# Last gate tile split into two token halves, with the gate, embedding, residual and final-scale steps pipelined per half on TensorE, ScalarE and VectorE

A Trainium2 kernel in raw Bass, reviewed for correctness before it was run.

## The reference

~~~python
import jax, jax.numpy as jnp
from jax import lax
import numpy as np
D_MODEL = 2048
BATCH = 1
SEQ = 512
DEPTH = 1
HEAD_DIM = 64
D_RWKV = 1024
D_FOX = D_MODEL - D_RWKV
H_RWKV = D_RWKV // HEAD_DIM
H_FOX = D_FOX // HEAD_DIM
D_DECAY_LORA = 64
D_AAA_LORA = 64
D_GATE_LORA = 160
D_FF = 4 * D_MODEL
D_PLE = 256
Q_BLOCK = 128
NORM_EPS = 1e-6
GN_EPS = 64e-5
N_SHIFT = 3 * D_RWKV + D_DECAY_LORA + D_AAA_LORA + D_GATE_LORA
D_IN = N_SHIFT + 3 * D_FOX + H_FOX
RWKV_SPLITS = [D_RWKV, 2 * D_RWKV, 3 * D_RWKV, 3 * D_RWKV + D_DECAY_LORA, 3 * D_RWKV + D_DECAY_LORA + D_AAA_LORA]
FOX_SPLITS = [D_FOX, 2 * D_FOX, 3 * D_FOX]
kernel_name = "hybrid_rwkv7_fox_parallel_heads"
def rmsnorm(x, g):
    xf = x.astype(jnp.float32)
    y = xf * lax.rsqrt(jnp.mean(xf * xf, axis=-1, keepdims=True) + NORM_EPS)
    return (y * g.astype(jnp.float32)).astype(x.dtype)
def rwkv7_mixer(z, w0, w2, a0, a2, g2, k_k, k_a, r_k, gn_w, gn_b):
    B, S, _ = z.shape
    f32 = jnp.float32
    r, k, v, xw, xa, xg = jnp.split(z, RWKV_SPLITS, axis=-1)
    w_log = -jax.nn.softplus(-(w0 + jnp.tanh(xw) @ w2)) - 0.5
    decay = jnp.exp(-jnp.exp(w_log.astype(f32)))
    a = jax.nn.sigmoid(a0 + xa @ a2)
    g = jax.nn.sigmoid(xg) @ g2
    def heads(t):
        return t.reshape(B, S, H_RWKV, HEAD_DIM).astype(f32)
    kk = heads(k * k_k)
    kk = kk / jnp.maximum(jnp.sqrt(jnp.sum(kk * kk, axis=-1, keepdims=True)), 1e-12)
    k = k * (1.0 + (a - 1.0) * k_a)
    r_h, k_h, v_h, w_h, a_h = heads(r), heads(k), heads(v), heads(decay), heads(a)
    def step(state, inp):
        r_t, w_t, k_t, v_t, kk_t, a_t = inp
        sa = jnp.einsum('bhvk,bhk->bhv', state, -kk_t)
        state = (state * w_t[:, :, None, :]
                 + sa[..., None] * (kk_t * a_t)[:, :, None, :]
                 + v_t[..., None] * k_t[:, :, None, :])
        y_t = jnp.einsum('bhvk,bhk->bhv', state, r_t)
        return state, y_t
    xs = tuple(jnp.moveaxis(t, 1, 0) for t in (r_h, w_h, k_h, v_h, kk, a_h))
    state0 = jnp.zeros((B, H_RWKV, HEAD_DIM, HEAD_DIM), f32)
    _, y = lax.scan(step, state0, xs)
    y = jnp.moveaxis(y, 0, 1)
    mu = jnp.mean(y, axis=-1, keepdims=True)
    var = jnp.mean(jnp.square(y - mu), axis=-1, keepdims=True)
    y = ((y - mu) * lax.rsqrt(var + GN_EPS)).reshape(B, S, D_RWKV)
    y = y * gn_w.astype(f32) + gn_b.astype(f32)
    bonus = jnp.sum(r_h * k_h * r_k.astype(f32), axis=-1, keepdims=True) * v_h
    y = y + bonus.reshape(B, S, D_RWKV)
    return (y * g.astype(f32)).astype(z.dtype)
def fox_mixer(q, k, v, f_logit, q_norm, k_norm):
    B, S, _ = q.shape
    nb = S // Q_BLOCK
    f32 = jnp.float32
    def heads(t):
        return t.reshape(B, S, H_FOX, HEAD_DIM).transpose(0, 2, 1, 3)
    qh = rmsnorm(heads(q), q_norm)
    kh = rmsnorm(heads(k), k_norm)
    vh = heads(v)
    log_f = jax.nn.log_sigmoid(f_logit.astype(f32))
    c = jnp.cumsum(log_f, axis=1).transpose(0, 2, 1)
    scale = HEAD_DIM ** -0.5
    qb = qh.reshape(B, H_FOX, nb, Q_BLOCK, HEAD_DIM).transpose(2, 0, 1, 3, 4)
    cb = c.reshape(B, H_FOX, nb, Q_BLOCK).transpose(2, 0, 1, 3)
    pos_q = jnp.arange(S, dtype=jnp.int32).reshape(nb, Q_BLOCK)
    pos_k = jnp.arange(S, dtype=jnp.int32)
    def block(args):
        q_blk, c_blk, pq = args
        logits = jnp.einsum('bhqd,bhkd->bhqk', q_blk, kh).astype(f32) * scale
        logits = logits + (c_blk[..., None] - c[:, :, None, :])
        logits = jnp.where(pq[:, None] >= pos_k[None, :], logits, -jnp.inf)
        probs = jax.nn.softmax(logits, axis=-1)
        return jnp.einsum('bhqk,bhkd->bhqd', probs.astype(vh.dtype), vh)
    o = lax.map(block, (qb, cb, pos_q))
    return o.transpose(1, 0, 3, 2, 4).reshape(B, S, D_FOX)
def setup_inputs(seed: int = 0) -> dict:
    key = jax.random.key(seed)
    ks = jax.random.split(key, 32)
    f32 = jnp.float32
    def nrm(k, shape, scale):
        return jax.random.normal(k, shape, f32) * scale
    L = DEPTH
    return {
        "x": nrm(ks[0], (BATCH, SEQ, D_MODEL), 1.0),
        "p": nrm(ks[1], (DEPTH, BATCH, SEQ, D_PLE), 1.0),
        "norm_mix": 1.0 + nrm(ks[2], (L, D_MODEL), 0.02),
        "w_in": nrm(ks[3], (L, D_MODEL, D_IN), D_MODEL ** -0.5),
        "mu_shift": 0.5 + nrm(ks[4], (L, N_SHIFT), 0.1),
        "w0": nrm(ks[5], (L, D_RWKV), 0.5),
        "w2": nrm(ks[6], (L, D_DECAY_LORA, D_RWKV), D_DECAY_LORA ** -0.5),
        "a0": nrm(ks[7], (L, D_RWKV), 0.1),
        "a2": nrm(ks[8], (L, D_AAA_LORA, D_RWKV), D_AAA_LORA ** -0.5),
        "g2": nrm(ks[9], (L, D_GATE_LORA, D_RWKV), D_GATE_LORA ** -0.5),
        "k_k": 0.85 + nrm(ks[10], (L, D_RWKV), 0.02),
        "k_a": 1.0 + nrm(ks[11], (L, D_RWKV), 0.02),
        "r_k": nrm(ks[12], (L, H_RWKV, HEAD_DIM), 0.1),
        "gn_w": 1.0 + nrm(ks[13], (L, D_RWKV), 0.02),
        "gn_b": nrm(ks[14], (L, D_RWKV), 0.02),
        "b_f": 3.0 + nrm(ks[15], (L, H_FOX), 1.0),
        "q_norm": 1.0 + nrm(ks[16], (L, HEAD_DIM), 0.02),
        "k_norm": 1.0 + nrm(ks[17], (L, HEAD_DIM), 0.02),
        "w_out": nrm(ks[18], (L, D_MODEL, D_MODEL), D_MODEL ** -0.5),
        "norm_mlp": 1.0 + nrm(ks[19], (L, D_MODEL), 0.02),
        "w_ff1": nrm(ks[20], (L, D_MODEL, D_FF), D_MODEL ** -0.5),
        "w_ff2": nrm(ks[21], (L, D_FF, D_MODEL), D_FF ** -0.5),
        "norm_ple": 1.0 + nrm(ks[22], (L, D_MODEL), 0.02),
        "w_ple_gate": nrm(ks[23], (L, D_MODEL, D_MODEL), D_MODEL ** -0.5),
        "w_ple_proj": nrm(ks[24], (L, D_PLE, D_MODEL), D_PLE ** -0.5),
        "norm_final": 1.0 + nrm(ks[25], (D_MODEL,), 0.02),
    }
def reference(x, p, norm_mix, w_in, mu_shift, w0, w2, a0, a2, g2, k_k, k_a, r_k, gn_w, gn_b,
              b_f, q_norm, k_norm, w_out, norm_mlp, w_ff1, w_ff2, norm_ple, w_ple_gate,
              w_ple_proj, norm_final):
    h = x
    for i in range(DEPTH):
        u = rmsnorm(h, norm_mix[i])
        z = u @ w_in[i]
        z_rw, z_fox = z[..., :N_SHIFT], z[..., N_SHIFT:]
        z_prev = jnp.pad(z_rw, ((0, 0), (1, 0), (0, 0)))[:, :-1]
        z_rw = z_rw + (z_prev - z_rw) * mu_shift[i]
        y_rw = rwkv7_mixer(z_rw, w0[i], w2[i], a0[i], a2[i], g2[i], k_k[i], k_a[i], r_k[i],
                           gn_w[i], gn_b[i])
        fq, fk, fv, ff = jnp.split(z_fox, FOX_SPLITS, axis=-1)
        y_fox = fox_mixer(fq, fk, fv, ff + b_f[i], q_norm[i], k_norm[i])
        h = h + jnp.concatenate([y_rw, y_fox], axis=-1) @ w_out[i]
        u = rmsnorm(h, norm_mlp[i])
        h = h + jnp.square(jax.nn.relu(u @ w_ff1[i])) @ w_ff2[i]
        gate = jax.nn.sigmoid(rmsnorm(h, norm_ple[i]) @ w_ple_gate[i])
        h = h + gate * (p[i] @ w_ple_proj[i])
    return rmsnorm(h, norm_final)
_drawn_inputs = setup_inputs
def setup_inputs(seed=0):
    import zlib
    import numpy as np
    out = dict(_drawn_inputs(seed))
    spreads = {}
    factors = {'norm_mix': 3.358,
     'a0': 2.994,
     'k_k': 200.0,
     'k_a': 5.58,
     'gn_w': 58.112,
     'gn_b': 62.768,
     'q_norm': 32.492,
     'k_norm': 37.654,
     'norm_mlp': 11.604,
     'norm_ple': 200.0,
     'norm_final': 20.369,
     'p': 8.0,
     'w_ple_gate': 8.0,
     'w_ple_proj': 8.0}
    for name, (base, spread) in spreads.items():
        noise = np.random.default_rng([zlib.crc32(name.encode()), seed]).standard_normal(out[name].shape)
        drawn = base * np.exp(spread * noise) if base else spread * noise
        out[name] = __import__('jax').numpy.asarray(drawn.astype(out[name].dtype))
    for name, factor in factors.items():
        out[name] = (out[name] * factor).astype(out[name].dtype)
    return out
~~~

## The kernel before

This version passed the check below.

Parts that the change does not touch are left out, as marked.

~~~python
import numpy as np
from contextlib import ExitStack
import concourse.bass as bass
from concourse import mybir
F32 = mybir.dt.float32
F32R = mybir.dt.float32r
ALU = mybir.AluOpType
ACT = mybir.ActivationFunctionType
AX = mybir.AxisListType
P = 128
D = 2048
T = 512
KT = D // P
HD = 64
DR = 1024
NPAIR = DR // P
FF = 4 * D
FG = FF // D
DPLE = 256
C = 64
NC = T // C
N_SHIFT = 3 * DR + 64 + 64 + 160
EPS = 1e-6
GN_EPS = 64e-5
UK = KT // 2
NEG = -1e30
Z_TILES = 50
Z_PAIR = 6
Z_COLUMNS = (DR, N_SHIFT, N_SHIFT + DR, N_SHIFT + 2 * DR, 0, 2 * DR)
Z_LEAD = 3
DECAY = float(np.exp(-0.5))
C_ID, C_ONE, C_MASK, C_LVT, C_LVL = 0, 128, 256, 384, 448
C_BLK, C_HEAD, C_CAUS = 832, 960, 974
C_EYE2, C_ROW = 1102, 1166
C_LOW = C_ROW + 3
C_SEL = C_ROW + 4
C_RESET = C_SEL + 32
C_SPREAD = C_RESET + T
C_COLS = C_SPREAD + 4 * P
def constants():
    c = np.zeros((P, C_COLS), np.float32)
    p = np.arange(P)
    j = p % C
    t = np.arange(C)
    c[:, C_ID:C_ID + P] = np.eye(P)
    c[:, C_ONE:C_ONE + P] = 1.0
    c[:, C_MASK:C_MASK + C] = t[None, :] > j[:, None]
    c[:, C_MASK + C:C_MASK + 2 * C] = t[None, :] >= j[:, None]
    for n in range(6):
        b = 1 << n
        c[:, C_LVL + n * C:C_LVL + (n + 1) * C] = (
            (j[:, None] // (2 * b) == t[None, :] // (2 * b)) & (j[:, None] % (2 * b) < b) & (t[None, :] % (2 * b) >= b))
    c[:, C_BLK:C_BLK + P] = (p[:, None] // HD == p[None, :] // HD) / HD
    c[:, C_HEAD + 6:C_HEAD + 8] = p[:, None] // HD == np.arange(2)[None, :]
    c[0:32, C_ROW] = 1.0
    c[32:, C_ROW] = 1.0 / HD
    c[0:32, C_ROW + 1] = 1e-24
    c[32:, C_ROW + 2] = EPS
    c[:, C_LOW] = np.where(p % 32 < 8, 0.0, -1.0)
    for n in (0, 8):
        c[:, C_SEL + n:C_SEL + n + 2] = p[:, None] // HD == np.arange(2)[None, :]
    c[:, C_EYE2:C_EYE2 + C] = t[None, :] == j[:, None]
    c[:, C_LVT:C_LVT + C] = (j[:, None] == t[None, :] + 1) & (j[:, None] % 2 == 1)
    c[:, C_CAUS:C_CAUS + P] = np.where(p[:, None] >= p[None, :], 0.0, NEG)
    for s in range(4):
        c[:, C_SPREAD + s * P:C_SPREAD + (s + 1) * P] = (p[:, None] // 32 == s) & (p[:, None] % 32 < 16) & (p[:, None] % 8 == p[None, :] // HD)
    c[:, C_RESET:C_RESET + T] = np.arange(T)[None, :] % C != 0
    return c
def build(nc, x, p, norm_mix, w_in, mu_shift, w0, w2, a0, a2, g2, k_k, k_a, r_k, gn_w, gn_b, b_f, q_norm,
          k_norm, w_out, norm_mlp, w_ff1, w_ff2, norm_ple, w_ple_gate, w_ple_proj, norm_final, consts, out):
    ctx = ExitStack()
    sems = {}
    def sg(name):
        if name not in sems:
            sems[name] = ctx.enter_context(nc.semaphore(name))
        return sems[name]
    def sb(name, shape, where, dt=F32):
        n = 4
        for s in shape[1:]:
            n *= s
        t = nc.alloc_sbuf_tensor_at(name, shape, dt, offset=where[0])
        where[0] += (n + 63) // 64 * 64
        return t
    top = [(nc.sbuf_base + 63) // 64 * 64]
    a_hi = sb("a_hi", [P, KT, T], top, F32R)
    a_lo = sb("a_lo", [P, KT, T], top, F32R)
    arena = top[0]
    b_hi = sb("b_hi", [P, KT, T], top, F32R)
    b_lo = sb("b_lo", [P, KT, T], top, F32R)
    arena_h = top[0]
    h = sb("h", [P, KT, T], top)
    h_end = top[0]
    w_raw = sb("w_raw", [P, 2, UK, P], top)
    w_hi = sb("w_hi", [P, 2, UK, P], top, F32R)
    w_lo = sb("w_lo", [P, 2, UK, P], top, F32R)
    rstd = sb("rstd", [P, T], top)
    row_at = [top[0]]
    sumsq = sb("sumsq", [P, T], top)
    sq = sb("sq", [P, 2, T], top)
    ev = sb("ev", [P, 2, T], top)
    row_mix = sb("row_mix", [P, T], row_at, F32R)
# ... lines 102 to 106 left out
    assert top[0] <= nc.sbuf_usable_end, (top[0], nc.sbuf_usable_end)
    def const(c, n, parts=slice(0, P)):
        return cst[parts, c:c + n]
    ident, ones, eye2 = const(C_ID, P), const(C_ONE, P), const(C_EYE2, C)
    acc = [nc.alloc_psum_tensor(f"acc{i}", [P, T], F32) for i in range(2)]
    bank = [nc.alloc_psum_tensor(f"bank{i}", [P, T], F32) for i in range(6)]
    def dram(name, shape):
        return nc.dram_tensor(name, shape, F32, kind="Internal").ap()
# ... lines 115 to 129 left out
    N_PAR = len(rows) + 4 + 1 + 4
    def pc(name, i=0):
        return par[:, bass.ds(col[name] + i, 1)]
    def flat(a):
# ... lines 134 to 221 left out
    H = NPAIR // 2
# ... lines 223 to 244 left out
    assert at[0] <= arena_h
    assert at[0] <= h_end - 3 * 2048 - 256 - 2048, (at[0], h_end)
    NB = 4
    H_X = KT // NB
    squares = [sq[:, 0, :], sq[:, 1, :], ev[:, 0, :], ev[:, 1, :]]
    at = [(nc.sbuf_base + 63) // 64 * 64]
    p_in = sb("p_in", [P, T // P, DPLE], at)
    p_hi = sb("p_hi", [P, 2, T], at, F32R)
    p_lo = sb("p_lo", [P, 2, T], at, F32R)
    pw = sb("pw", [P, 2, 2, P], at)
    pw_hi = sb("pw_hi", [P, 2, 2, P], at, F32R)
    pw_lo = sb("pw_lo", [P, 2, 2, P], at, F32R)
    p_t = sb("p_t", [P, 2, T], at)
    gt = sb("gt", [P, 2, T], at)
    ot = sb("ot", [P, KT, T], at)
    token_rstd = sb("token_rstd", [P, T // P], at)
    assert at[0] <= arena
    hrt = sb("hrt", [P, T], top)
    qs = sb("qs", [P, 1], top)
    assert top[0] <= nc.sbuf_usable_end, (top[0], nc.sbuf_usable_end)
    Z_ODD = 2
    M_OUT = Z_TILES
    M_FF = M_OUT + KT
    M_GATE = M_FF + FG * 2 * KT
    turn_banks = [bank[2], bank[4], bank[5], acc[0], bank[0], acc[1], bank[1]]
    logit_banks = [[bank[2][:, 0:P], bank[2][:, P:3 * P], bank[3][:, 0:3 * P], bank[4][:, :]],
                   [bank[1][:, 0:P], bank[0][:, 0:2 * P], bank[1][:, P:], bank[5][:, :]]]
    prob_banks = [[bank[2][:, :], bank[3][:, P:], bank[4][:, 0:2 * P], bank[3][:, 0:P]],
                  [bank[0][:, :], bank[5][:, P:], bank[1][:, 0:2 * P], bank[5][:, 0:P]]]
    last_prob_banks = [prob_banks[0][0:2] + [acc[0][:, 0:2 * P], bank[3][:, 0:P]],
                       [bank[0][:, :], bank[1][:, P:], bank[2][:, 0:2 * P], bank[1][:, 0:P]]]
    prts = [prt, pr[:, 0, :, :]]
    with nc.Block() as block:
        @block.sync
        def _(sp):
            def unit(slot, src, n):
                sp.wait_ge(sg("w_split"), n + 1)
                sp.dma_start(w_raw[:, slot, :, :], src).then_inc(sg(f"w_landed{slot}"), 16)
            def stream(view, row, column, m, tiles, outer=0):
                with sp.Fori(0, tiles // 2) as i:
                    for b in range(2):
                        for s in range(2):
                            unit(s, view[:, row + s * UK:row + (s + 1) * UK, bass.ds(i * (2 * P) + (column + b * P), P)],
                                 i * 4 + outer + Z_ODD + 2 * m + 2 * b + s)
            sp.dma_start(cst[:, :], consts[:, 0:C_RESET]).then_inc(sg("first_landed"), 16)
            sp.wait_ge(sg("cleared"), 1)
            def row_pair(name, a, n):
                return prow[col[name]:col[name] + n, 0, :], flat(a).rearrange("a (n q) -> (a n) q", q=P)
            sp.dma_start(*row_pair(*rows[0])).then_inc(sg("first_landed"), 16)
# ... lines 294 to 315 left out
            def pair_units(i, m, t):
                for s in range(2):
                    sp.wait_ge(sg("w_split"), i * (2 * Z_PAIR) + (Z_ODD + 2 * m + s + 1))
                    sp.sem_inc(sg("waits_taken"), 1)
                    sp.dma_start(w_raw[:, s, :, :], w_in_v[:, s * UK:(s + 1) * UK, bass.ds(i * P + (Z_COLUMNS[t] + (m - 2) // Z_PAIR * P), P)]).then_inc(
                        sg(f"w_landed{s}"), 16)
            def load_pair(i):
                sp.wait_ge(sg("side_inputs_used"), i + 1)
                sp.sem_inc(sg("waits_taken"), 1)
                sp.dma_start(wa_in[0:64, :], w2[0, :, bass.ds(i * P, P)]).then_inc(sg("side_landed"), 16)
                sp.dma_start(wa_in[64:128, :], a2[0, :, bass.ds(i * P, P)]).then_inc(sg("side_landed"), 16)
# ... lines 327 to 352 left out
            sp.wait_ge(sg("ab_stored"), 16 * NPAIR + 32)
            sp.wait_ge(sg("unit_done"), 2 + Z_ODD + 2 * Z_TILES)
            def load_early(m):
                sp.dma_start(x_t[:, :, :, :], ab_d[:, m, 0:4:2, :, :]).then_inc(sg("early_landed"), 16)
# ... lines 357 to 436 left out
        def _(pe):
# ... lines 438 to 586 left out
            ROWS, TURNED = 0, 1
# ... lines 588 to 767 left out
            def half_tile(b, k0, u, beside=None, ready=None):
                pe.wait_ge(sg("w_split"), u + 3)
                for k in range(UK):
                    if ready:
# ... lines 772 to 776 left out
                    if k == UK - 1:
                        last.then_inc(sg("unit_done"), 1)
                    if beside and k % (UK // 2) == UK // 2 - 1:
                        beside(k // (UK // 2))
# ... lines 781 to 795 left out
            def gate(k):
                n = k % NB
                f = slice(k * P, (k + 1) * P)
                mm(bank[n][:, :], g2a[:, f], sga[:, :], start=False, stop=True).then_inc(sg("gates_done"), 1)
            def gates_begun(i):
                pe.wait_ge(sg("y_scaled"), NB * i + NB)
# ... lines 802 to 828 left out
            with pe.Fori(0, KT // 2) as i:
                for b in range(2):
                    pe.wait_ge(sg("half_taken"), KT - 1 + b)
                    pe.wait_ge(sg("acc_taken"), i * 2 + (M_OUT + b + 1))
                    half_tile(b, 0, i * 2 + (Z_ODD + 2 * M_OUT + KT + b))
            tiles(M_FF, 2, b_hi, b_lo, ready=2 * KT, beside=lambda u: spread_sumsq(1) if u == 1 else None)
            tiles(M_FF + 2, KT - 2, b_hi, b_lo)
            tiles(M_FF + KT, KT, a_hi, a_lo, ready=3 * KT)
            with pe.Fori(0, FG - 1) as g:
                tiles(M_FF + 2 * KT, KT, b_hi, b_lo, outer=g * (2 * KT))
                tiles(M_FF + 3 * KT, KT, a_hi, a_lo, ready=g * KT + 4 * KT, outer=g * (2 * KT))
            def prepare(u):
                if u == 1:
                    spread_sumsq(2)
                    pe.wait_ge(sg("p_landed"), 16)
                    for k in range(2):
                        for q in range(T // P):
                            last = nc.tensor.transpose(bank[k][:, q * P:(q + 1) * P], p_in[:, q, k * P:(k + 1) * P], ident)
                    last.then_inc(sg("p_transposed"), 1)
            def embed(i, b):
                pe.wait_ge(sg("p_split"), 1)
                pe.wait_ge(sg("ple_split"), 2 * i + b + 3)
                pe.wait_ge(sg("ple_taken"), 2 * i + b + 1)
                for k in range(2):
                    mm(bank[b][:, :], pw_hi[:, b, k, :], p_hi[:, k, :], start=k == 0, stop=False)
                    mm(bank[b][:, :], pw_hi[:, b, k, :], p_lo[:, k, :], start=False, stop=False)
                    last = mm(bank[b][:, :], pw_lo[:, b, k, :], p_hi[:, k, :], start=False, stop=k == 1)
                last.then_inc(sg("ple_done"), 1)
            tiles(M_GATE, 2, b_hi, b_lo, ready=(3 + FG) * KT, after=embed, beside=prepare)
            tiles(M_GATE + 2, KT - 2, b_hi, b_lo, after=lambda i, b: embed(i + 1, b))
            def turn_tokens(u):
                cb, q = u // 4, u % 4
                pe.wait_ge(sg("final_ready"), 4 * cb + 4)
                if u == 3:
                    pe.wait_ge(sg("acc_taken"), 1 + M_GATE + KT)
                if u == 4:
                    pe.wait_ge(sg("ple_taken"), 1 + KT)
                if u == 5:
                    pe.wait_ge(sg("acc_taken"), 2 + M_GATE + KT)
                if u == 6:
                    pe.wait_ge(sg("ple_taken"), 2 + KT)
                if u >= 7:
                    pe.wait_ge(sg("out_ready_odd" if u % 2 == 0 else "out_ready_even"), (u - 7) // 2 + 1)
                for j in range(4):
                    last = nc.tensor.transpose(turn_banks[u % 7][:, j * P:(j + 1) * P], h[:, 4 * cb + j, q * P:(q + 1) * P], ident)
                last.then_inc(sg("final_transposed"), 1)
            def sum_tokens(src, first):
                for q in range(T // P):
                    last = mm(bank[3][:, q:q + 1], src[:, q * P:(q + 1) * P], const(C_ONE, 1), start=first and q == 0, stop=not first, skip_group_check=True)
                return last
            for u in range(5):
                turn_tokens(u)
            pe.wait_ge(sg("squares_summed"), 1 + KT * 4)
            sum_tokens(sumsq, True)
            pe.wait_ge(sg("squares_ready"), 4 * KT)
            sum_tokens(sq[:, 1, :], False).then_inc(sg("sumsq_spread"), 1)
            for u in range(5, KT):
                turn_tokens(u)
        @block.scalar
        def _(act):
            act.sem_inc(sg("fox_taken"), 1)
            act.sem_inc(sg("fox_stored"), 16)
            act.sem_inc(sg("features_stored"), 32)
            act.sem_inc(sg("ab_stored"), 16)
            for s in range(2):
                act.sem_inc(sg(f"w_landed{s}"), 32)
            act.sem_inc(sg("w_hi_ready"), Z_ODD)
            A = nc.scalar.activation
            def settled():
                act.sem_inc(sg("waits_taken"), 1)
            def hi_unit(s, i, m, outer=0, a_turn=2):
                act.wait_ge(sg(f"w_landed{s}"), i * (16 * a_turn) + outer * 16 + 16 * (m + 3))
                act.wait_ge(sg("unit_done"), i * (2 * a_turn) + outer * 2 + (Z_ODD + 2 * m + s + 1))
                A(w_hi[:, s, :, :], w_raw[:, s, :, :], ACT.Copy).then_inc(sg("w_hi_ready"), 1)
            def next_units(i, m, outer=0, between=None):
                for s in range(2):
                    hi_unit(s, i, m + 1, outer)
                    if between and s == 0:
                        between()
            def fold(hi, gain, f, n, b, gains=True):
                act.wait_ge(sg("h_ready"), n + 1)
                if gains:
                    A(hi[:, bass.ds(f, 1), :], h[:, bass.ds(f, 1), :], ACT.Copy, scale=pc(gain, f)).then_inc(sg("operand_hi_ready"), 1)
                act.wait_ge(sg("squares_summed"), n + 1)
                settled()
                A(sq[:, b:b + 1, :], h[:, bass.ds(f, 1), :], ACT.Square).then_inc(sg("squares_ready"), 1)
            def root(n):
                act.wait_ge(sg("mean_square_ready"), n + 1)
# ... lines 917 to 920 left out
            for f in range(KT):
                act.wait_ge(sg("h_ready"), f + 1)
                A(a_hi[:, f, :], h[:, f, :], ACT.Copy, scale=pc("norm_mix", f)).then_inc(sg("operand_hi_ready"), 1)
                if f >= NB:
                    act.wait_ge(sg("x_squares_summed"), f // NB)
                A(squares[f % NB], h[:, f, :], ACT.Square).then_inc(sg("squares_ready"), 1)
                if f == 2:
                    act.wait_ge(sg("narrow_landed"), 32)
                    A(nw_hi[:, :, :], nw[:, :, :], ACT.Copy).then_inc(sg("narrow_hi_ready"), 1)
                if f == 9:
                    hi_unit(0, 0, 0)
# ... lines 932 to 950 left out
            def once(_, at):
                if at == 2:
                    act.wait_ge(sg("f_prepared"), 1)
                    A(f2[:, :], f2[:, :], ACT.Exp, scale=-1.0).then_inc(sg("f_exp"), 1)
                    act.wait_ge(sg("f_exp"), 1)
                    A(f2[:, :], f2[:, :], ACT.Ln, bias=cst[0:16, C_ONE:C_ONE + 1]).then_inc(sg("f_log"), 1)
# ... lines 957 to 965 left out
                if at == 6:
                    act.wait_ge(sg("lora_shifted"), 3)
                    A(sga[:, :], t2[:, :], ACT.Sigmoid)
                    A(spread_r[:, :, :], hrt[0:96, 0:3 * P].rearrange("p (s n) -> p s n", s=3), ACT.Copy)
                    A(sgb[:, :], ks[:, :], ACT.Sigmoid).then_inc(sg("lora_features_ready"), 1)
            def exps(i, k, rows=range(T // P)):
                for q in rows:
# ... lines 973 to 986 left out
            def square_qk(i):
                act.wait_ge(sg("qk_landed"), i * 32 + 32)
                for k, src in enumerate((qin, k_in)):
                    A(sq[:, k, :], src[:, :], ACT.Square).then_inc(sg("qk_squares_ready"), 1)
            def gate_decays(i):
                act.wait_ge(sg("lora_multiplied"), i + 1)
                settled()
                A(lw[:, :], bank[0][:, :], ACT.Sigmoid, bias=pc("w0", i)).then_inc(sg("sigmoids_ready"), 1)
                A(av[:, :], bank[1][:, :], ACT.Sigmoid, bias=pc("a0", i)).then_inc(sg("sigmoids_ready"), 1)
            def head_roots(i):
                act.wait_ge(sg("head_means_ready"), i + 1)
# ... lines 998 to 1152 left out
            def square(i):
                for n in range(NB):
                    act.wait_ge(sg("y_centred"), NB * i + n + 1)
                    A(squares[n], y_all[:, NB * i + n, :], ACT.Square).then_inc(sg("y_squares_ready"), 1)
            def roots(i):
                act.wait_ge(sg("head_means_ready"), NPAIR + i + 1)
                A(hrt[:, :], hrt[:, :], ACT.Sqrt).then_inc(sg("head_roots_ready"), 1)
            def affine(i):
                for n in range(NB):
                    act.wait_ge(sg("y_scaled"), NB * i + n + 1)
                    y = y_all[:, NB * i + n, :]
                    A(y, y, ACT.Identity, bias=pc("gn_b", NB * i + n), scale=pc("gn_w", NB * i + n)).then_inc(sg("y_affine"), 1)
            def y_hi(k):
                act.wait_ge(sg("y_finished"), k + 1)
# ... lines 1167 to 1182 left out
            def hidden(g):
                def body(i, b):
                    act.wait_ge(sg("relu_squared"), 2 * i + g * KT + (b + 1))
                    settled()
                    A(a_hi[:, bass.ds(2 * i + b, 1), :], sq[:, b:b + 1, :], ACT.Copy).then_inc(sg("operand_hi_ready"), 1)
                return body
            stage(M_FF, 2, body=hidden(0), between=lambda: root(1))
# ... lines 1190 to 1196 left out
            def prepare():
# ... lines 1198 to 1202 left out
                A(p_hi[:, :, :], p_t[:, :, :], ACT.Copy).then_inc(sg("p_hi_ready"), 1)
            def gated(i, b):
                act.wait_ge(sg("gate_scaled"), 2 * i + (b + 1))
                A(gt[:, b, :], ev[:, b, :], ACT.Sigmoid).then_inc(sg("gate_ready"), 1)
                fold(None, None, 2 * i + b, 2 * i + (b + 3 * KT), b, gains=False)
                f = bass.ds(2 * i + b, 1)
                A(h[:, f, :], h[:, f, :], ACT.Copy, scale=pc("norm_final", 2 * i + b)).then_inc(sg("final_ready"), 1)
            def ple_units(i, b):
                act.wait_ge(sg(f"ple_landed{b}"), i * 16 + 16)
                act.wait_ge(sg("ple_done"), i * 2 + b + 1)
                A(pw_hi[:, b, :, :], pw[:, b, :, :], ACT.Copy).then_inc(sg("ple_hi_ready"), 1)
            ple_units(0, 0)
            next_units(0, M_GATE, between=prepare)
            gated(0, 0)
            ple_units(0, 1)
            next_units(0, M_GATE + 1)
            gated(0, 1)
            with act.Fori(0, KT // 2 - 2) as i:
                for b in range(2):
                    ple_units(i + 1, b)
                    next_units(i, M_GATE + 2 + b)
                    gated(i + 1, b)
            i = KT // 2 - 1
            ple_units(i, 0)
            next_units(i, M_GATE)
            gated(i, 0)
            ple_units(i, 1)
            gated(i, 1)
            act.wait_ge(sg("mean_square_ready"), 4)
            A(token_rstd[:, :], token_rstd[:, :], ACT.Sqrt).then_inc(sg("rms_ready"), 1)
            act.wait_ge(sg("token_rstd_ready"), 1)
            for u in range(0, KT, 2):
                act.wait_ge(sg("final_transposed"), u + 1)
                A(ot[:, u, :], turn_banks[u % 7][:, :], ACT.Copy, scale=token_rstd[:, u % 4:u % 4 + 1]).then_inc(sg("out_ready_even"), 1)
        @block.vector
        def _(dve):
            V = nc.vector
            for name, n in (("xt_taken", 2), ("w_split", 2 + Z_ODD), ("acc_taken", 2), ("side_inputs_used", 1),
                            ("ple_split", 2), ("ple_taken", 2)):
                dve.sem_inc(sg(name), n)
            chain = [0, 0, 0]
            def then(ins):
                ins.then_inc(sg("dve_chain"), 1)
                chain[0] += 1
                dve.wait_ge(sg("dve_chain"), chain[0] + (chain[1] * chain[2] if chain[2] else 0))
            def chained(i, steps):
                chain[1], chain[2] = i, steps
                return chain[0] + steps
            def unchained(turns, end):
                assert end == chain[0], f"steps a turn: {chain[0] - end + chain[2]}"
                chain[0] += chain[2] * (turns - 1)
                chain[1], chain[2] = 0, 0
            def lo_unit(s, n, width=P):
                dve.wait_ge(sg("w_hi_ready"), n + 1)
                V.tensor_tensor(w_lo[:, s, :, 0:width], w_raw[:, s, :, 0:width], w_hi[:, s, :, 0:width].bitcast(F32),
                                ALU.subtract).then_inc(sg("w_split"), 1)
            def next_units(i, m, outer=0, early=None, between=None):
                if early:
# ... lines 1261 to 1269 left out
            def mean_square(n, sums=bank[3], rows=1):
                dve.wait_ge(sg("sumsq_spread"), n + 1)
                V.tensor_scalar(tmp[:, :], sums[:, :], 1.0 / (rows * D), EPS, ALU.mult, ALU.add).then_inc(sg("mean_square_ready"), 1)
            def invert_root(n):
                dve.wait_ge(sg("rms_ready"), n + 1)
# ... lines 1275 to 1278 left out
            def stage(m, count, outer=0, body=None, early=None, between=None):
                with dve.Fori(0, count // 2) as i:
                    for b in range(2):
                        if b:
                            next_units(i, m + b, outer)
                        else:
                            next_units(i, m, outer, early, between)
                        dve.wait_ge(sg("unit_done"), i * 4 + outer * 2 + (2 + Z_ODD + 2 * (m + b + 1)))
                        body(i, b)
            def take_x(f, b):
# ... lines 1289 to 1294 left out
            for f in range(KT):
# ... lines 1296 to 1298 left out
                if f == 3:
                    dve.wait_ge(sg("narrow_hi_ready"), 1)
                    V.tensor_tensor(nw_lo[:, :, :], nw[:, :, :], nw_hi[:, :, :].bitcast(F32), ALU.subtract).then_inc(sg("narrow_split"), 1)
                if f == 11:
                    lo_unit(0, Z_ODD)
# ... lines 1304 to 1307 left out
            dve.wait_ge(sg("narrow_done"), 1)
            V.tensor_tensor(ev[0:48, 0, :], bank[0][0:48, :], rstd[0:48, :], ALU.mult).then_inc(sg("odd_ready"), 1)
            def project(i, b):
                for part in range(2):
                    dve.wait_ge(sg(f"ev_free{part}"), 16)
                V.tensor_tensor(ev[:, b, :], acc[b][:, :], rstd[:, :], ALU.mult).then_inc(sg("acc_taken"), 1)
            stage(0, 2, body=project)
            def pair_tiles(i, m, beside, count=Z_PAIR):
                for t in range(count):
                    b = (m + t) % 2
                    for s in range(2):
                        lo_unit(s, i * (2 * Z_PAIR) + (Z_ODD + 2 * (m + t + 1) + s))
                        if s:
                            dve.wait_ge(sg("unit_done"), i * (2 * Z_PAIR) + (2 + Z_ODD + 2 * (m + t + 1)))
                            dve.wait_ge(sg(f"ev_free{b}"), i * 48 + 16 * ((m + t) // 2 + 1))
                            V.tensor_tensor(ev[:, b, :], acc[b][:, :], rstd[:, :], ALU.mult).then_inc(sg("acc_taken"), 1)
                        beside(i, 2 * t + s + 1)
            def shift(dst, src, mu, parts=P):
                then(V.tensor_tensor(dif[0:parts, :], src[0:parts, 0:T], src[0:parts, 1:], ALU.subtract))
                return V.scalar_tensor_tensor(dst, dif[0:parts, :], mu[0:parts, :], src[0:parts, 1:], ALU.mult, ALU.add)
            def once(_, at):
                if at == 2:
                    dve.wait_ge(sg("once_landed"), 16 * 10)
                    then(V.tensor_scalar(fin[:, :], fin[:, :], bf[:, :], None, ALU.add))
                    then(V.tensor_scalar(f1[:, :], fin[:, :], -1.0, None, ALU.mult))
                    V.tensor_tensor(f2[:, :], fin[:, :], f1[:, :], ALU.max).then_inc(sg("f_prepared"), 1)
                    then(V.tensor_scalar(f3[:, :], fin[:, :], 0.0, None, ALU.min))
                if at == 3:
                    dve.wait_ge(sg("f_log"), 1)
                    then(V.tensor_tensor(f3[:, :], f3[:, :], f2[:, :], ALU.subtract))
                    then(V.memset(f2[:, :], 1.0))
                    V.tensor_tensor_scan(f1[:, :], f2[:, :], f3[:, :], 0.0, ALU.mult, ALU.add).then_inc(sg("f_cumulated"), 1)
                    dve.wait_ge(sg("f_cumulated"), 1)
                    V.tensor_scalar(f3[:, :], f1[:, :], -1.0, None, ALU.mult).then_inc(sg("c_ready"), 1)
                    then(V.tensor_scalar(qs[:, :], par[:, 120:121], HD ** -0.5, None, ALU.mult))
                if at == 4:
                    dve.wait_ge(sg("cleared"), 7)
                    shift(t1[:, :], xin_wa, pc("mu", 24)).then_inc(sg("lora_shifted"), 1)
                    dve.wait_ge(sg("lora_shifted"), 1)
                    shift(t2[:, :], xin_g, pc("mu", 25)).then_inc(sg("lora_shifted"), 1)
# ... lines 1348 to 1566 left out
            def inverse_roots(i):
                dve.wait_ge(sg("head_sums_done"), NPAIR + i + 1)
                V.tensor_scalar(hrt[:, :], bank[5][:, :], 1.0 / HD, GN_EPS, ALU.mult, ALU.add).then_inc(sg("head_means_ready"), 1)
                dve.wait_ge(sg("head_roots_ready"), NPAIR + i + 1)
                V.reciprocal(hrt[:, :], hrt[:, :]).then_inc(sg("head_inverse_ready"), 1)
                split_rows(slice(0, P), NPAIR + i)
            def scale(i):
                for n in range(NB):
                    y = y_all[:, NB * i + n, :]
# ... lines 1576 to 1589 left out
            def grow_half(m):
                f = slice(m, m + 1)
                dve.wait_ge(sg("unit_done"), 2 + Z_ODD + 2 * M_OUT + m + 1)
                V.tensor_tensor(h[:, f, :], h[:, f, :], acc[m % 2][:, :].rearrange("p (a t) -> p a t", a=1), ALU.add).then_inc(sg("half_taken"), 1)
            fox_lo()
            centre(0)
# ... lines 1596 to 1608 left out
            def grow(i, b):
                V.tensor_tensor(h[:, bass.ds(2 * i + b, 1), :], h[:, bass.ds(2 * i + b, 1), :], acc[b][:, :].rearrange("p (a t) -> p a t", a=1),
                                ALU.add).then_inc(sg("acc_taken"), 1)
            def grown(hi, lo, gain, n_h, n_op, n_acc):
                def body(i, b):
                    grow(i, b)
                    dve.wait_ge(sg("acc_taken"), 2 * i + (n_acc + b + 3))
                    dve.sem_inc(sg("h_ready"), 1)
                    fold(hi, lo, gain, 2 * i + b, 2 * i + (b + n_op))
# ... lines 1618 to 1620 left out
            with dve.Fori(0, KT // 2) as i:
                for b in range(2):
                    u = Z_ODD + 2 * M_OUT + KT + b
                    lo_unit(1 - b, i * 2 + (u + 1))
                    dve.wait_ge(sg("unit_done"), i * 2 + (u + 3))
                    body(i, b)
            lo_unit(1, Z_ODD + 2 * M_FF + 1)
            def hidden(g):
                def body(i, b):
                    V.scalar_tensor_tensor(ev[:, b, :], acc[b][:, :], 0.0, rstd[:, :], ALU.max, ALU.mult).then_inc(sg("acc_taken"), 1)
                    dve.wait_ge(sg("acc_taken"), 2 * i + g * (2 * KT) + (M_FF + b + 3))
                    V.tensor_tensor(sq[:, b, :], ev[:, b, :], ev[:, b, :], ALU.mult).then_inc(sg("relu_squared"), 1)
                    dve.wait_ge(sg("operand_hi_ready"), 2 * i + g * KT + (b + 3 * KT + 1))
                    V.tensor_tensor(a_lo[:, bass.ds(2 * i + b, 1), :], sq[:, b:b + 1, :], a_hi[:, bass.ds(2 * i + b, 1), :].bitcast(F32),
# ... lines 1635 to 1648 left out
            def ple_unit(n, b):
                dve.wait_ge(sg("ple_hi_ready"), n + 1)
                V.tensor_tensor(pw_lo[:, b, :, :], pw[:, b, :, :], pw_hi[:, b, :, :].bitcast(F32), ALU.subtract).then_inc(sg("ple_split"), 1)
            def gated(i, b):
                n = 2 * i + b
                dve.wait_ge(sg("unit_done"), i * 4 + (2 + Z_ODD + 2 * (M_GATE + b + 1)))
                V.tensor_tensor(ev[:, b, :], acc[b][:, :], rstd[:, :], ALU.mult).then_inc(sg("acc_taken"), 1)
                dve.wait_ge(sg("acc_taken"), 2 * i + (M_GATE + b + 3))
                dve.sem_inc(sg("gate_scaled"), 1)
                dve.wait_ge(sg("gate_ready"), n + 1)
                dve.wait_ge(sg("ple_done"), n + 3)
                V.tensor_tensor(gt[:, b, :], gt[:, b, :], bank[b][:, :], ALU.mult).then_inc(sg("ple_taken"), 1)
                dve.wait_ge(sg("ple_taken"), n + 3)
                V.tensor_tensor(h[:, bass.ds(n, 1), :], h[:, bass.ds(n, 1), :], gt[:, b:b + 1, :], ALU.add).then_inc(sg("h_ready"), 1)
            ple_unit(0, 0)
            next_units(0, M_GATE, early=lambda: mean_square(2), between=split_p)
            gated(0, 0)
            ple_unit(1, 1)
            next_units(0, M_GATE + 1)
            gated(0, 1)
            with dve.Fori(0, KT // 2 - 2) as i:
                for b in range(2):
                    ple_unit(2 * i + (b + 2), b)
                    next_units(i, M_GATE + 2 + b)
                    gated(i + 1, b)
            i = KT // 2 - 1
            ple_unit(2 * i, 0)
            next_units(i, M_GATE)
            gated(i, 0)
            ple_unit(2 * i + 1, 1)
            gated(i, 1)
            dve.wait_ge(sg("sumsq_spread"), 4)
            V.tensor_scalar(token_rstd[:, :], bank[3][:, 0:T // P], 1.0 / D, EPS, ALU.mult, ALU.add).then_inc(sg("mean_square_ready"), 1)
            dve.wait_ge(sg("rms_ready"), 4)
            V.reciprocal(token_rstd[:, :], token_rstd[:, :]).then_inc(sg("token_rstd_ready"), 1)
            dve.wait_ge(sg("token_rstd_ready"), 1)
            for u in range(1, KT, 2):
                dve.wait_ge(sg("final_transposed"), u + 1)
                V.tensor_scalar(ot[:, u, :], turn_banks[u % 7][:, :], token_rstd[:, u % 4:u % 4 + 1], None, ALU.mult).then_inc(sg("out_ready_odd"), 1)
        @block.gpsimd
        def _(pool):
            G = nc.gpsimd
            pool.sem_inc(sg("squares_summed"), 2 + KT)
            G.memset(prow[:, :, :], 0.0).then_inc(sg("cleared"), 1)
            def sums(n):
                pool.wait_ge(sg("sumsq_spread"), n)
                G.memset(sumsq[:, :], 0.0).then_inc(sg("cleared"), 1)
                pool.wait_ge(sg("cleared"), n + 8)
                def add(i, b):
                    pool.wait_ge(sg("squares_ready"), 2 * i + (n * KT + b + 1))
                    G.tensor_tensor(sumsq[:, :], sumsq[:, :], sq[:, b, :], ALU.add).then_inc(sg("squares_summed"), 1)
                    pool.wait_ge(sg("squares_summed"), 2 * i + (n * KT + b + 3))
                with pool.Fori(0, KT // 2 - (n == 3)) as i:
                    for b in range(2):
                        add(i, b)
                if n == 3:
                    add(KT // 2 - 1, 0)
            for k in range(4):
                pool.wait_ge(sg("h_ready"), 4 * k + 4)
                pool.dma_start(h_v[:, 4 * k:4 * k + 4, :], h[:, 4 * k:4 * k + 4, :]).then_inc(sg("h_stored"), 16)
            pool.wait_ge(sg("odd_ready"), 1)
            for b, r in enumerate((slice(0, 32), slice(32, 48))):
                pool.dma_start(zo_d[r, :], ev[r, 0, :]).then_inc(sg(f"ev_free{b}"), 16)
            pool.wait_ge(sg("operand_split"), KT)
            pool.wait_ge(sg("h_stored"), 64)
# ... lines 1714 to 1717 left out
            def store_tile(i, n):
                pool.wait_ge(sg("acc_taken"), i * Z_PAIR + (n + 3))
                pool.dma_start(z_d[tile(i * Z_PAIR + n), :, :].rearrange("a p t -> (a p) t"), ev[:, n % 2, :]).then_inc(sg(f"ev_free{n % 2}"), 16)
            def load_tile(i, n, dst, landed):
                pool.wait_ge(sg(f"ev_free{n % 2}"), i * (8 * Z_PAIR) + 16 * (n // 2 + 2))
                pool.sem_inc(sg("waits_taken"), 1)
                pool.dma_start(dst, z_d[tile(i * Z_PAIR + n), :, :].rearrange("a p t -> (a p) t")).then_inc(sg(landed), 16)
            def turn_pair(i, n, used=True):
# ... lines 1726 to 1756 left out
            load_tile(i, n + 1, rin[:, 1:], "rin_landed")
            pool.wait_ge(sg("unit_done"), 2 + Z_ODD + 2 * Z_TILES)
            G.tensor_copy(xx[:, 0:2, :, :], eye2[:, None, None, :].broadcast_to([P, 2, NPAIR, C])).then_inc(sg("cleared"), 1)
            pool.wait_ge(sg("k_squares_ready"), NPAIR)
# ... lines 1761 to 1794 left out
_INS = ["x", "p", "norm_mix", "w_in", "mu_shift", "w0", "w2", "a0", "a2", "g2", "k_k", "k_a", "r_k", "gn_w", "gn_b",
        "b_f", "q_norm", "k_norm", "w_out", "norm_mlp", "w_ff1", "w_ff2", "norm_ple", "w_ple_gate", "w_ple_proj",
        "norm_final"]
def kernel(**inputs):
# ... lines 1799 to 1802 left out
    for name in _INS + ["consts"]:
        a = constants() if name == "consts" else np.ascontiguousarray(inputs[name])
        arrays[f"in_{name}"] = a
        args.append(nc.dram_tensor(f"in_{name}", a.shape, mybir.dt.from_np(a.dtype), kind="ExternalInput").ap())
    args.append(nc.dram_tensor("out", (1, T, D), F32, kind="ExternalOutput").ap())
# ... lines 1808 to 1811 left out
~~~

## The change

The tail of the kernel is a serial chain: the last gate GEMM, the scaling, the sigmoid, the product with the embedding, the residual add, the square and the final gain. The change peels the last two gate tiles out of the loop and computes the last one as two groups of 256 tokens. VectorE and ScalarE can then process the first half while TensorE computes the second. The embedding matmul for that tile moves ahead of the GEMM, and four semaphores that are finished early in the kernel are reused, with their old counts as offsets.

~~~diff
--- before.py
+++ after.py
@@ -23,8 +23,9 @@
 EPS = 1e-6
 GN_EPS = 64e-5
 UK = KT // 2
 NEG = -1e30
+AGAIN = {"half_scaled": ("narrow_split", 1), "half_weighed": ("odd_ready", 1), "half_grown": ("f_prepared", 1), "half_gate_ready": ("narrow_hi_ready", 1)}
 Z_TILES = 50
 Z_PAIR = 6
 Z_COLUMNS = (DR, N_SHIFT, N_SHIFT + DR, N_SHIFT + 2 * DR, 0, 2 * DR)
 Z_LEAD = 3
@@ -70,11 +71,14 @@
           k_norm, w_out, norm_mlp, w_ff1, w_ff2, norm_ple, w_ple_gate, w_ple_proj, norm_final, consts, out):
     ctx = ExitStack()
     sems = {}
     def sg(name):
+        name = AGAIN[name][0] if name in AGAIN else name
         if name not in sems:
             sems[name] = ctx.enter_context(nc.semaphore(name))
         return sems[name]
+    def past(name):
+        return AGAIN[name][1]
     def sb(name, shape, where, dt=F32):
         n = 4
         for s in shape[1:]:
             n *= s
@@ -265,8 +269,9 @@
     Z_ODD = 2
     M_OUT = Z_TILES
     M_FF = M_OUT + KT
     M_GATE = M_FF + FG * 2 * KT
+    token_halves = (slice(0, T // 2), slice(T // 2, T))
     turn_banks = [bank[2], bank[4], bank[5], acc[0], bank[0], acc[1], bank[1]]
     logit_banks = [[bank[2][:, 0:P], bank[2][:, P:3 * P], bank[3][:, 0:3 * P], bank[4][:, :]],
                    [bank[1][:, 0:P], bank[0][:, 0:2 * P], bank[1][:, P:], bank[5][:, :]]]
     prob_banks = [[bank[2][:, :], bank[3][:, P:], bank[4][:, 0:2 * P], bank[3][:, 0:P]],
@@ -854,12 +859,26 @@
                     mm(bank[b][:, :], pw_hi[:, b, k, :], p_lo[:, k, :], start=False, stop=False)
                     last = mm(bank[b][:, :], pw_lo[:, b, k, :], p_hi[:, k, :], start=False, stop=k == 1)
                 last.then_inc(sg("ple_done"), 1)
             tiles(M_GATE, 2, b_hi, b_lo, ready=(3 + FG) * KT, after=embed, beside=prepare)
-            tiles(M_GATE + 2, KT - 2, b_hi, b_lo, after=lambda i, b: embed(i + 1, b))
+            tiles(M_GATE + 2, KT - 4, b_hi, b_lo, after=lambda i, b: embed(i + 1, b))
+            pe.wait_ge(sg("acc_taken"), M_GATE + KT - 1)
+            gemm(acc[0][:, :], b_hi, b_lo, Z_ODD + 2 * (M_GATE + KT - 2))
+            embed(KT // 2 - 1, 0)
+            pe.wait_ge(sg("acc_taken"), M_GATE + KT)
+            embed(KT // 2 - 1, 1)
+            for s in range(2):
+                pe.wait_ge(sg("w_split"), Z_ODD + 2 * (M_GATE + KT - 1) + s + 3)
+            for t in token_halves:
+                for kt in range(KT):
+                    wh, wl = w_hi[:, kt // UK, kt % UK, :], w_lo[:, kt // UK, kt % UK, :]
+                    mm(acc[1][:, t], wh, b_hi[:, kt, t], start=kt == 0, stop=False)
+                    mm(acc[1][:, t], wh, b_lo[:, kt, t], start=False, stop=False)
+                    last = mm(acc[1][:, t], wl, b_hi[:, kt, t], start=False, stop=kt == KT - 1)
+                last.then_inc(sg("unit_done"), 1)
             def turn_tokens(u):
                 cb, q = u // 4, u % 4
-                pe.wait_ge(sg("final_ready"), 4 * cb + 4)
+                pe.wait_ge(sg("final_ready"), 4 * cb + (4 if cb < 3 or q < 2 else 5))
                 if u == 3:
                     pe.wait_ge(sg("acc_taken"), 1 + M_GATE + KT)
                 if u == 4:
                     pe.wait_ge(sg("ple_taken"), 1 + KT)
@@ -879,9 +898,9 @@
             for u in range(5):
                 turn_tokens(u)
             pe.wait_ge(sg("squares_summed"), 1 + KT * 4)
             sum_tokens(sumsq, True)
-            pe.wait_ge(sg("squares_ready"), 4 * KT)
+            pe.wait_ge(sg("squares_ready"), 4 * KT + 1)
             sum_tokens(sq[:, 1, :], False).then_inc(sg("sumsq_spread"), 1)
             for u in range(5, KT):
                 turn_tokens(u)
         @block.scalar
@@ -1226,9 +1245,16 @@
             ple_units(i, 0)
             next_units(i, M_GATE)
             gated(i, 0)
             ple_units(i, 1)
-            gated(i, 1)
+            act.wait_ge(sg("squares_summed"), 4 * KT)
+            for a, t in enumerate(token_halves):
+                act.wait_ge(sg("half_scaled"), past("half_scaled") + a + 1)
+                A(gt[:, 1, t], ev[:, 1, t], ACT.Sigmoid).then_inc(sg("half_gate_ready"), 1)
+            for a, t in enumerate(token_halves):
+                act.wait_ge(sg("half_grown"), past("half_grown") + a + 1)
+                A(sq[:, 1, t], h[:, KT - 1, t], ACT.Square).then_inc(sg("squares_ready"), 1)
+                A(h[:, KT - 1, t], h[:, KT - 1, t], ACT.Copy, scale=pc("norm_final", KT - 1)).then_inc(sg("final_ready"), 1)
             act.wait_ge(sg("mean_square_ready"), 4)
             A(token_rstd[:, :], token_rstd[:, :], ACT.Sqrt).then_inc(sg("rms_ready"), 1)
             act.wait_ge(sg("token_rstd_ready"), 1)
             for u in range(0, KT, 2):
@@ -1675,9 +1701,18 @@
             ple_unit(2 * i, 0)
             next_units(i, M_GATE)
             gated(i, 0)
             ple_unit(2 * i + 1, 1)
-            gated(i, 1)
+            dve.wait_ge(sg("ple_done"), KT + 2)
+            for a, t in enumerate(token_halves):
+                dve.wait_ge(sg("unit_done"), 2 + Z_ODD + 2 * (M_GATE + KT) - 1 + a)
+                V.tensor_tensor(ev[:, 1, t], acc[1][:, t], rstd[:, t], ALU.mult).then_inc(sg("half_scaled"), 1)
+                dve.wait_ge(sg("half_gate_ready"), past("half_gate_ready") + a + 1)
+                V.tensor_tensor(gt[:, 1, t], gt[:, 1, t], bank[1][:, t], ALU.mult).then_inc(sg("half_weighed"), 1)
+                dve.wait_ge(sg("half_weighed"), past("half_weighed") + a + 1)
+                V.tensor_tensor(h[:, KT - 1, t], h[:, KT - 1, t], gt[:, 1, t], ALU.add).then_inc(sg("half_grown"), 1)
+            dve.sem_inc(sg("acc_taken"), 1)
+            dve.sem_inc(sg("ple_taken"), 1)
             dve.wait_ge(sg("sumsq_spread"), 4)
             V.tensor_scalar(token_rstd[:, :], bank[3][:, 0:T // P], 1.0 / D, EPS, ALU.mult, ALU.add).then_inc(sg("mean_square_ready"), 1)
             dve.wait_ge(sg("rms_ready"), 4)
             V.reciprocal(token_rstd[:, :], token_rstd[:, :]).then_inc(sg("token_rstd_ready"), 1)
~~~

## The check

The check is the build for the chip, then a run in the instruction-level simulator with its race detector on. The run must end, and the outputs must be finite and agree with the reference within bounds. The ways it can end:

A. it passes
B. a data race: two accesses to the same memory (SBUF, PSUM or DRAM) that nothing orders, a PSUM bank conflict among them
C. a semaphore race: a wait that different increments can meet, or an increment or clear that is not ordered with a wait and can change what the wait sees
D. deadlock or hang: instructions wait on each other for ever, whether the build finds the cycle, the simulator stops, or the run times out
E. NaN or inf turns up in an output or on the way
F. wrong values: finite, but they differ from the reference by more than the check allows
G. a read of memory that was never written or still holds another tile's data, or an access out of bounds
H. the build refuses the kernel: no space, an operand or instruction that the hardware rules do not allow, or a check of the builder such as low-precision accumulation
I. the chip stops the program with an error

## The review, before the run

**Peeled loop.** `tiles(M_GATE + 2, KT - 4, ...)` now runs six trips, so its embeds cover pairs 1 to 6. `embed(KT // 2 - 1, 0)` and `embed(KT // 2 - 1, 1)` supply pair 7. The waits `acc_taken >= M_GATE + KT - 1` and `M_GATE + KT` follow the rule that tile m needs m+1. The last `w_split` waits follow the u+3 rule. All safe.

**Early embed.** PE blocks in `embed(7, 1)` until `ple_split >= 18`, which comes after VectorE's `gated(7, 0)`.
- That needs tile 14's GEMM and `embed(7, 0)`, both already issued.
- ScalarE's `ple_units(7, 1)` itself waits on PE only for `ple_done >= 16`.
- No cycle is visible.

**unit_done.** After tile 14 it is 2 + Z_ODD + 2(M_GATE + 15). The halves raise it by one each, matching `2 + Z_ODD + 2 * (M_GATE + KT) - 1 + a`.

**Reused semaphores.** `narrow_split`, `odd_ready`, `f_prepared` and `narrow_hi_ready` each receive one visible increment, from the engine that increments them again here. Their old waits lie far earlier, with many handshakes in between. The offset of 1 is right.

**Sums and final scale.**
- `squares_ready` ends at 4·16 + 1 = 65, and PE waits for 65. GpSimd needs at most 63.
- `squares_summed >= 64` means tile 13's use of `sq[:, 1]` is finished.
- `final_ready` is 16 after half 0 and 17 after half 1. `turn_tokens` asks for 16 when q < 2 and 17 otherwise.

**SBUF reuse.** `ev[:, 1]` and `gt[:, 1]` were released by tile 13's handshakes. VectorE waits on `half_weighed` before it reads its own `gt`. ScalarE waits on `half_grown` before it squares `h`.

**Trailing sem_incs.** `acc_taken` reaches M_GATE + KT + 2 and `ple_taken` reaches 18, as `turn_tokens(5)` and `turn_tokens(6)` need. PE has also waited for `squares_ready` 65 by then, which lies after every VectorE read of `acc[1]` and `bank[1]`.

**ScalarE/VectorE order.** ScalarE runs both sigmoids before it waits for `half_grown`. VectorE needs only the matching sigmoid for each half, so there is no deadlock.

**Least trusted: `acc[1]` shared by the two halves.** `acc[1]` is `[P, T]` fp32, 512 × 4 = 2048 bytes per partition, which is exactly one PSUM bank. PE writes `acc[1][:, 0:256]`, increments `unit_done`, and goes straight on to 48 matmuls into `acc[1][:, 256:512]`, with no wait between the halves.

That increment releases VectorE's `V.tensor_tensor(ev[:, 1, t], acc[1][:, t], rstd[:, t], ALU.mult)` on columns 0:256. The read therefore lands in the middle of PE's second group. The columns are disjoint, but the bank and all four quadrants are the same. Nothing orders this read against PE's second-half writes.

The Trainium skill's "PSUM — Partial Sum Buffer" page says that a TensorE write and a VectorE access to one bank and quadrant collide even at disjoint columns. The hardware neither arbitrates nor stalls. The page's rule is to guard by bank and quadrant, not by address.

The old code waited for both units of a tile before touching its accumulator, so the ordinary gate tiles never had this overlap. A second bank for one half would remove it. Making PE wait for `half_scaled` would also remove it.

The second half's `start` clears the written bits of the whole bank but not the data. Half 0 has already closed its group, so its values survive, and the fault is the concurrent access rather than the arithmetic.

The remaining doubt is whether the detector compares PSUM accesses by bank or only by bytes. By bytes, this version would pass.

Chances: A 19%, B 70%, C 4%, D 2%, E 0.5%, F 1.5%, G 1%, H 1.5%, I 0.5%.

Forecast: B

## The result

The version failed with a data race.

~~~text
PsumBankConflict: PSUM bank conflict (core 0): DVE READ(acc1) and the earlier PE WRITE(acc1) both use PSUM bank 1, partitions 0-31, and nothing orders them: the earlier instruction is PE instruction #14189 and engine DVE is only synchronized with PE instructions through #14170. Two engines may not access one 2048-byte PSUM bank within the same 32-partition quadrant at the same time, reads included and whether or not their bytes overlap (here partitions 0-127 on PE and 0-127 on DVE): the bank is one single-ported RAM per partition and the hardware does not arbitrate. On trn2 the NEFF runs to completion and NRT reports TRAINIUM_NC_ERROR_TYPE_PSUM_COLLISION (NRT_EXEC_COMPLETED_WITH_ERR, code 1004), a colliding read can return corrupted data and a colliding Activation or DVE write is mostly dropped; measured for every pairing of a PE write, an Activation read or write and a DVE read or write in one block, clean across quadrants and across banks. Order the two with a semaphore wait, or put them on different banks. (neuron-cc's scheduler fences such pairs, in a pass concourse does not run; Tile serializes the accesses to each PSUM bank.)
Prior Instruction I-4628 :  PE Matmult out=[dt.float32@acc1_set+256:[[512, 128], [1, 256]]] in=[dt.float32r@b_hi_51_set+3328:[[8192, 128], [1, 256]], dt.float32r@w_hi_55_set+768:[[2048, 128], [1, 128]]] start_tensor_calc=False stop_tensor_calc=False tile_size=(128, 128) tile_position=(0, 0) 
Current Instruction I-8276 : DVE TensorTensor wait:S[unit_done]>=423 out=[dt.float32@ev_60_set+512:[[1024, 128], [1, 256]]] in=[dt.float32@acc1_set:[[512, 128], [1, 256]], dt.float32@rstd_57_set:[[512, 128], [1, 256]]] op=AluOpType.mult  update:S[narrow_split]++1
~~~

## The repair

A later version passed the same check. Against the failing version:

~~~diff
--- before.py
+++ after.py
@@ -862,30 +862,32 @@
             tiles(M_GATE, 2, b_hi, b_lo, ready=(3 + FG) * KT, after=embed, beside=prepare)
             tiles(M_GATE + 2, KT - 4, b_hi, b_lo, after=lambda i, b: embed(i + 1, b))
             pe.wait_ge(sg("acc_taken"), M_GATE + KT - 1)
             gemm(acc[0][:, :], b_hi, b_lo, Z_ODD + 2 * (M_GATE + KT - 2))
             embed(KT // 2 - 1, 0)
             pe.wait_ge(sg("acc_taken"), M_GATE + KT)
             embed(KT // 2 - 1, 1)
             for s in range(2):
                 pe.wait_ge(sg("w_split"), Z_ODD + 2 * (M_GATE + KT - 1) + s + 3)
-            for t in token_halves:
+            for t, dst in zip(token_halves, (acc[1], acc[0])):
+                if dst is acc[0]:
+                    pe.wait_ge(sg("acc_taken"), M_GATE + KT + 1)
                 for kt in range(KT):
                     wh, wl = w_hi[:, kt // UK, kt % UK, :], w_lo[:, kt // UK, kt % UK, :]
-                    mm(acc[1][:, t], wh, b_hi[:, kt, t], start=kt == 0, stop=False)
-                    mm(acc[1][:, t], wh, b_lo[:, kt, t], start=False, stop=False)
-                    last = mm(acc[1][:, t], wl, b_hi[:, kt, t], start=False, stop=kt == KT - 1)
+                    mm(dst[:, t], wh, b_hi[:, kt, t], start=kt == 0, stop=False)
+                    mm(dst[:, t], wh, b_lo[:, kt, t], start=False, stop=False)
+                    last = mm(dst[:, t], wl, b_hi[:, kt, t], start=False, stop=kt == KT - 1)
                 last.then_inc(sg("unit_done"), 1)
             def turn_tokens(u):
                 cb, q = u // 4, u % 4
                 pe.wait_ge(sg("final_ready"), 4 * cb + (4 if cb < 3 or q < 2 else 5))
                 if u == 3:
-                    pe.wait_ge(sg("acc_taken"), 1 + M_GATE + KT)
+                    pe.wait_ge(sg("acc_taken"), 2 + M_GATE + KT)
                 if u == 4:
                     pe.wait_ge(sg("ple_taken"), 1 + KT)
                 if u == 5:
                     pe.wait_ge(sg("acc_taken"), 2 + M_GATE + KT)
                 if u == 6:
                     pe.wait_ge(sg("ple_taken"), 2 + KT)
                 if u >= 7:
                     pe.wait_ge(sg("out_ready_odd" if u % 2 == 0 else "out_ready_even"), (u - 7) // 2 + 1)
                 for j in range(4):
@@ -1699,19 +1701,19 @@
                     gated(i + 1, b)
             i = KT // 2 - 1
             ple_unit(2 * i, 0)
             next_units(i, M_GATE)
             gated(i, 0)
             ple_unit(2 * i + 1, 1)
             dve.wait_ge(sg("ple_done"), KT + 2)
             for a, t in enumerate(token_halves):
                 dve.wait_ge(sg("unit_done"), 2 + Z_ODD + 2 * (M_GATE + KT) - 1 + a)
-                V.tensor_tensor(ev[:, 1, t], acc[1][:, t], rstd[:, t], ALU.mult).then_inc(sg("half_scaled"), 1)
+                V.tensor_tensor(ev[:, 1, t], acc[1 - a][:, t], rstd[:, t], ALU.mult).then_inc(sg("half_scaled"), 1)
                 dve.wait_ge(sg("half_gate_ready"), past("half_gate_ready") + a + 1)
                 V.tensor_tensor(gt[:, 1, t], gt[:, 1, t], bank[1][:, t], ALU.mult).then_inc(sg("half_weighed"), 1)
                 dve.wait_ge(sg("half_weighed"), past("half_weighed") + a + 1)
                 V.tensor_tensor(h[:, KT - 1, t], h[:, KT - 1, t], gt[:, 1, t], ALU.add).then_inc(sg("half_grown"), 1)
             dve.sem_inc(sg("acc_taken"), 1)
             dve.sem_inc(sg("ple_taken"), 1)
             dve.wait_ge(sg("sumsq_spread"), 4)
             V.tensor_scalar(token_rstd[:, :], bank[3][:, 0:T // P], 1.0 / D, EPS, ALU.mult, ALU.add).then_inc(sg("mean_square_ready"), 1)
             dve.wait_ge(sg("rms_ready"), 4)
~~~

## Which parts matter

Each of these was run through the same check:

- only the part of the repair at lines 871 to 876 (from `for t in token_halves:`) of the failing version: gave wrong values ("output 0 (1, 512, 2048): relative error 4.599e-02 (under 2e-2 is asked for); farthest at (0, 412, 2044): -28.335344314575195 for -61.57477569580078")
- only the part of the repair at lines 882 to 882 (from `pe.wait_ge(sg("acc_taken"), 1 + M_GATE + KT)`) of the failing version: failed with a data race, as before
- only the part of the repair at lines 1708 to 1708 (from `V.tensor_tensor(ev[:, 1, t], acc[1][:, t], rstd[:, t], ALU.mult).then_`) of the failing version: failed with a data race, as before
- the repair without its part at lines 871 to 876 (from `for t in token_halves:`) of the failing version: failed with a data race, as before
- the repair without its part at lines 882 to 882 (from `pe.wait_ge(sg("acc_taken"), 1 + M_GATE + KT)`) of the failing version: failed with a data race, as before
- the repair without its part at lines 1708 to 1708 (from `V.tensor_tensor(ev[:, 1, t], acc[1][:, t], rstd[:, t], ALU.mult).then_`) of the failing version: gave wrong values ("output 0 (1, 512, 2048): relative error 4.599e-02 (under 2e-2 is asked for); farthest at (0, 412, 2044): -28.335344314575195 for -61.57477569580078")

## Why

**The fault.** `acc` tensors are `[P, T]` in fp32. That is 512 × 4 = 2048 bytes per partition, so `acc[1]` fills one PSUM bank. The change makes PE run two accumulation groups into it, `mm(acc[1][:, t], wh, b_hi[:, kt, t], ...)` for each `t in token_halves`. After the first group `last.then_inc(sg("unit_done"), 1)` fires, and PE enters the second group without a wait.

VectorE waits for `2 + Z_ODD + 2 * (M_GATE + KT) - 1 + a`. M_GATE is 66 + 128 = 194, so for `a = 0` this is 2 + 2 + 420 − 1 = 423. The message shows that wait, `wait:S[unit_done]>=423`, on the read of columns 0:256 of `acc1`.

The PE write in the message is at `acc1_set+256`, in the second half. Its moving operand is at `b_hi_51_set+3328`, which is 6 × 512 + 256, and its weights are at `w_hi_55_set+768`, which is 6 × 128. So this is `kt` 6, and the `wh` by `b_hi` product is the first of that `kt`'s three. It is matmul 6 × 3 + 1 = 19 of the second group. The tool's numbers agree: 14189 − 14170 = 19, so #14170 fits the last matmul of the first half. The semaphore orders VectorE behind that one and behind nothing later. The bytes are disjoint, but the bank and quadrants are the same.

**The repair.** It has three parts, and the runs show that none can be left out.

- Lines 871 to 876 send the second half to `acc[0]`. This removes the reported conflict: VectorE reads one bank while PE writes another. Without this part the race remains. Alone, it ends the race but gives wrong values, because VectorE still reads the second half from `acc[1]`.
- Line 1708 reads `acc[1 - a]`, so the read follows the data. Without it the result has the same error as above, farthest at `(0, 412, 2044)`. Token 412 is in the second half and column 2044 is in the last tile. By the code, columns 256:512 of `acc[1]` then still hold the product of the odd tile before.
- Line 882 makes `turn_tokens(3)`, whose bank is `acc[0]`, wait for `2 + M_GATE + KT`. The old value is reached once tile `M_GATE + KT - 2` has been taken. The new one needs VectorE's trailing `dve.sem_inc(sg("acc_taken"), 1)`, which follows both half reads. Without it a data race was reported. By the code, it lies between the transposes into `acc[0]` and VectorE's read of the second half, but that message is not printed.

Together they cure the fault: the two reported accesses are now on separate banks, and the next write to `acc[0]` waits for VectorE's read.

**Not settled.** The added wait `pe.wait_ge(sg("acc_taken"), M_GATE + KT + 1)` was never run apart from the bank switch. By the code, PE has already waited in `embed(KT // 2 - 1, 1)` for `ple_split` 18. VectorE issues that increment after it has taken tile `M_GATE + KT - 2`, so the wait may be redundant.

Keeping one bank and making PE wait for the first `half_scaled` before the second group would also order the pair; not run. The repair leaves the peeled loop, the early embeds and the reused semaphores as they are in the failing version.

## On a chip

Yes, it would do harm when the two accesses overlap in time, which the missing wait allows. The Trainium skill's "PSUM — Partial Sum Buffer" page reports that a TensorE write beside a VectorE read of one bank and quadrant raises `PSUM_COLLISION` (status 1004) and mostly returns wrong data to the reader, disjoint columns included. This kernel was not shown running on a chip.

## The review in hindsight

The review was right, in letter and in cause. The deciding step was to compute that `acc[1]` is "exactly one PSUM bank" and then to see that PE goes on to 48 more matmuls "with no wait between the halves", while the first `unit_done` already releases VectorE. It also set aside the bank-wide clearing by the second group's `start` as harmless here, which kept the concurrent access apart from the arithmetic.

One remark was too short. "A second bank for one half would remove it" holds for the reported conflict, but the bank switch alone gave wrong values in the runs. With `acc[0]` as the second bank, the read index must change as well. `turn_tokens(3)`, whose bank in `turn_banks` is `acc[0]`, must also wait for the later `acc_taken` count, as its omission brought a data race back. Both lines are printed, so these consequences could have been traced.

## What to carry to other kernels

When a change splits one accumulator tile into pieces so that a consumer can start early, check whether the pieces share a PSUM bank and quadrant. Disjoint columns do not make a TensorE write and a VectorE access safe together. If a piece moves to another bank, follow every reader of that piece and every later user of the new bank. Here a missed reader gave wrong values, and an outdated wait at the bank's next use gave a race.
